# A change to a kernel

A Trainium2 kernel in Tile. Each change is traced through the code before it is run; then its result is given, and at the end why.

## The inputs

From the reference program:

~~~python
D_MODEL = 1024
BATCH = 1
SEQ = 256
DEPTH = 1
CHUNK = 64
Q_BLOCK = 128
EPS = 1e-6
ROPE_THETA = 10000.0
DA_HEADS = 4
DA_HEAD_DIM = 64
DA_V_DIM = 2 * DA_HEAD_DIM
DA_QK_WIDTH = DA_HEADS * 2 * DA_HEAD_DIM
DA_WIDTH = DA_HEADS * DA_V_DIM
HG_HEADS = 4
HG_KEY_DIM = 128
HG_V_DIM = 128
HG_WIDTH = HG_HEADS * HG_KEY_DIM
N_BRANCHES = 2
IN_SPLITS = [DA_QK_WIDTH, DA_QK_WIDTH, DA_WIDTH,
             HG_WIDTH, HG_WIDTH, HG_HEADS * HG_V_DIM, HG_HEADS * HG_V_DIM,
             D_MODEL, D_MODEL]
IN_COLS = sum(IN_SPLITS)
N_EXPERTS = 32
TOP_K = 4
D_EXPERT = D_MODEL
SWIGLU_LIMIT = 7.0
SWIGLU_ALPHA = 1.702
MOE_BLOCK = 256
kernel_name = "hybrid_diffattn_hgrn2_moe_block"
_drawn_inputs = setup_inputs
def setup_inputs(seed: int = 0) -> dict:
    key = jax.random.key(seed)
    ks = jax.random.split(key, 32)
    nrm = lambda k, shape, s: jax.random.normal(k, shape, jnp.float32) * s
    gain = lambda k, shape: 1.0 + 0.05 * jax.random.normal(k, shape, jnp.float32)
    L, D, E = DEPTH, D_MODEL, N_EXPERTS
    return {
        "x": nrm(ks[0], (BATCH, SEQ, D), 1.0),
        "c": nrm(ks[1], (BATCH, D), 1.0),
        "w_mod": nrm(ks[2], (L, D, 6 * D), 0.5 * D ** -0.5),
        "b_mod": nrm(ks[3], (L, 6 * D), 0.02),
        "norm_pre_mix": gain(ks[4], (L, D)),
        "norm_post_mix": gain(ks[5], (L, D)),
        "w_in": nrm(ks[6], (L, D, IN_COLS), D ** -0.5),
        "da_lambda_q1": nrm(ks[7], (L, DA_HEAD_DIM), 0.1),
        "da_lambda_k1": nrm(ks[8], (L, DA_HEAD_DIM), 0.1),
        "da_lambda_q2": nrm(ks[9], (L, DA_HEAD_DIM), 0.1),
        "da_lambda_k2": nrm(ks[10], (L, DA_HEAD_DIM), 0.1),
        "da_subln": gain(ks[11], (L, DA_V_DIM)),
        "hg_lb_logits": nrm(ks[12], (L + 1, HG_WIDTH), 0.1),
        "hg_norm": gain(ks[13], (L, HG_V_DIM)),
        "w_branch_a": nrm(ks[14], (L, DA_WIDTH, D), DA_WIDTH ** -0.5),
        "w_branch_b": nrm(ks[15], (L, HG_HEADS * HG_V_DIM, D), (HG_HEADS * HG_V_DIM) ** -0.5),
        "w_out": nrm(ks[16], (L, D, D), D ** -0.5),
        "norm_pre_ffn": gain(ks[17], (L, D)),
        "norm_post_ffn": gain(ks[18], (L, D)),
        "router_w": nrm(ks[19], (L, D, E), D ** -0.5),
        "router_b": nrm(ks[20], (L, E), 0.01),
        "w_gate_up": nrm(ks[21], (L, E, D, 2 * D_EXPERT), D ** -0.5),
        "b_gate_up": nrm(ks[22], (L, E, 2 * D_EXPERT), 0.02),
        "w_down": nrm(ks[23], (L, E, D_EXPERT, D), D_EXPERT ** -0.5),
        "b_down": nrm(ks[24], (L, E, D), 0.02),
    }
def setup_inputs(seed=0):
    import zlib
    import numpy as np
    out = dict(_drawn_inputs(seed))
    spreads = {}
    factors = {'da_lambda_q1': 2.699,
     'da_lambda_k1': 3.796,
     'da_lambda_q2': 8.0,
     'da_lambda_k2': 7.882,
     'hg_lb_logits': 5.893,
     'norm_post_ffn': 3.997,
     'router_b': 3.634,
     'b_gate_up': 8.0,
     'b_down': 8.0}
    for name, (base, spread) in spreads.items():
        noise = np.random.default_rng([zlib.crc32(name.encode()), seed]).standard_normal(out[name].shape)
        drawn = base * np.exp(spread * noise) if base else spread * noise
        out[name] = __import__('jax').numpy.asarray(drawn.astype(out[name].dtype))
    for name, factor in factors.items():
        out[name] = (out[name] * factor).astype(out[name].dtype)
    return out
~~~

## The kernel

This version passes the check below. Parts that the changes do not touch are left out, as marked.

~~~python
import math
from collections import deque
from contextlib import ExitStack, nullcontext
import numpy as np
import concourse.bass as bass
import concourse.tile as tile
from concourse import mybir
from concourse.masks import make_identity
from concourse._compat import with_exitstack
F32 = mybir.dt.float32
F32R = mybir.dt.float32r
BF16 = mybir.dt.bfloat16
I32 = mybir.dt.int32
AF = mybir.ActivationFunctionType
ALU = mybir.AluOpType
AX = mybir.AxisListType
ET = mybir.EngineType
PSUM = bass.MemoryType.PSUM
P = 128
D = 1024
S = 256
KD = D // P
NT = S // P
NE = 32
TOPK = 4
DFF = 1024
H = 4
EPS = 1e-6
LIMIT = 7.0
ALPHA = 1.702
LAMBDA_INIT = 0.8 - 0.6 * math.exp(0.0)
CH = 64
U = 32
CA = 96
KI = (4, 8)
EB = 2
GB = 4
BIG = 3.0e38
NA = 16
NM = 2
LASTS = 27
NEG = float(np.finfo(np.float32).min)
@with_exitstack
def kernel_body(ctx, tc, a, out):
    nc = tc.nc
    const = ctx.enter_context(tc.tile_pool(name="const", bufs=1, side="left"))
    arena = ctx.enter_context(tc.tile_pool(name="arena", bufs=1, side="left"))
    small = ctx.enter_context(tc.tile_pool(name="small", bufs=4, side="left"))
    lctx = ExitStack()
    late = lctx.enter_context(tc.tile_pool(name="late", bufs=1, side="right"))
    psa = ctx.enter_context(tc.tile_pool(name="psa", bufs=4, space=PSUM))
    psb = ctx.enter_context(tc.tile_pool(name="psb", bufs=2, space=PSUM))
    psc = ctx.enter_context(tc.tile_pool(name="psc", bufs=2, space=PSUM))
    def bank(pool, *shape):
        t = pool.tile([P, 512], F32, name="bank")
        if not shape:
            return t
        if len(shape) == 2:
            return t[:, : shape[0] * shape[1]].rearrange("p (a b) -> p a b", b=shape[1])
        return t[:, : shape[0]]
    piece = lambda i, dt=F32: (arena if i < NA else mo).tile([P, 2048], dt, name="piece", tag=f"ar{i}", bufs=1)
    held = {}
    def ar(i):
        if i not in held:
            held[i] = piece(i)
        return held[i]
    slots = deque()
    def use(*pieces):
        slots.clear()
        slots.extend(pieces)
    def chunk(src, *shape):
        v = part(spot(), 0, *shape)
        nc.sync.dma_start(v, src)
        return v
    def spot():
        slots.rotate(-1)
        return piece(slots[-1])
    def part(t, off, *shape):
        t = ar(t) if isinstance(t, int) else t
        v = t[:, off : off + int(np.prod(shape))]
        if len(shape) == 2:
            return v.rearrange("p (a b) -> p a b", b=shape[1])
        if len(shape) == 3:
            return v.rearrange("p (a b c) -> p a b c", b=shape[1], c=shape[2])
        return v
    ordered = {}
    def seq(engine, f):
        with tc.issue_after(ordered[engine].ins) if engine in ordered else nullcontext():
            ordered[engine] = f()
    V, A, T, G_ = "vector", "scalar", "tensor", "gpsimd"
    now = lambda engine, f: f()
    parts = deque((11, 12, 13))
    def split(v, n, m, order=False):
        hi = late.tile([P, 2048], F32R, name="hi", bufs=3).rearrange("p (a b) -> p a b", b=m)
        (seq if order else now)(A, lambda: nc.scalar.copy(hi, v))
        lo = piece(parts[0], F32R).rearrange("p (a b) -> p a b", b=m)
        parts.rotate(-1)
        (seq if order else now)(V, lambda: nc.vector.tensor_tensor(lo, v, hi.bitcast(F32), ALU.subtract))
        return hi, lo
    def split_between(v, m, before):
        hi = late.tile([P, 2048], F32R, name="hi", bufs=3).rearrange("p (a b) -> p a b", b=m)
        lo = piece(parts[0], F32R).rearrange("p (a b) -> p a b", b=m)
        parts.rotate(-1)
        for i in range(2):
            before(i)
            h = slice(2 * i, 2 * i + 2)
            seq(A, lambda: nc.scalar.copy(hi[:, h], v[:, h]))
            seq(V, lambda: nc.vector.tensor_tensor(lo[:, h], v[:, h], hi[:, h].bitcast(F32), ALU.subtract))
        return hi, lo
    def mm3(out, lhs, rhs, start, stop):
        (ah, al), (bh, bl) = lhs, rhs
        nc.tensor.matmul(out, ah, bh, start=start, stop=False, skip_group_check=True)
        nc.tensor.matmul(out, ah, bl, start=False, stop=False, skip_group_check=True)
        return nc.tensor.matmul(out, al, bh, start=False, stop=stop, skip_group_check=True)
    rows = lambda ap, r0, n: ap[r0 : r0 + n * P, :].rearrange("(k p) n -> p k n", p=P)
    as_rows = lambda ap: ap.rearrange("(r q) -> r q", q=P)
    one_row = lambda ap: ap.rearrange("(o q) -> o q", o=1)
    x = const.tile([P, NT, D], F32, name="x")
    nc.sync.dma_start(x, a["x"].rearrange("(t p) d -> p t d", p=P))
    crow = late.tile([KD, P], F32, name="crow")
    nc.sync.dma_start(crow, as_rows(a["c"]))
    vec = late.tile([P, P], F32, name="vec")
# ... lines 123 to 125 left out
    def mod_loads(h, between=()):
        ws, between = [], list(between)
        for i in range(KD // 2):
            w = part(piece(slots.popleft()), 0, 2, 2, 512)
            for m in range(2):
                nc.sync.dma_start(w[:, m], rows(a["w_mod"], 2 * P * i, 2)[:, :, 512 * (2 * m + h) : 512 * (2 * m + h + 1)])
                for r0, r1, n in between[:2]:
                    nc.sync.dma_start(vec[r0:r1], as_rows(a[n]))
                del between[:2]
            ws.append(w)
        return ws
    use(1, 4, 5, 6)
    mods = mod_loads(0, vec_rows)
    ident = const.tile([P, P], F32, name="ident")
    make_identity(nc, ident)
    mhalf = const.tile([P, 8], F32, name="mhalf")
    nc.gpsimd.memset(mhalf, -0.5)
    ones = late.tile([P, P], F32, name="ones")
    nc.gpsimd.memset(ones, 1.0)
    lower = late.tile([P, P], F32, name="lower")
    nc.gpsimd.affine_select(out=lower, in_=ones, pattern=[[1, P]], compare_op=ALU.is_gt, fill=0.0,
                            base=0, channel_multiplier=-1)
    iota = const.tile([P, S + CA], F32, name="iota")
    nc.gpsimd.iota(iota, pattern=[[1, S + CA]], base=1, channel_multiplier=0, allow_small_or_imprecise_dtypes=True)
    xn2 = const.tile([P, NT, D], F32, name="xn2")
    acc = const.tile([P, NT, D], F32, name="acc")
    gw2 = const.tile([P, KD], F32, name="gw2")
    s2 = late.tile([P, D], F32, name="s2")
    bgu = const.tile([96, 2 * DFF], BF16, name="bgu")
    sel = const.tile([96, NE], BF16, name="sel")
    cols = late.tile([P, P], F32, name="cols")
    modc = const.tile([P, 32], F32, name="modc")
    sa1 = late.tile([P, KD], F32, name="sa1")
    sa2 = const.tile([P, KD], F32, name="sa2")
    posm = const.tile([P, NT, NE], F32, name="posm")
    gates = const.tile([P, NT, NE], F32, name="gates")
    counts = const.tile([1, NE + 1], I32, name="counts")
# ... lines 163 to 167 left out
    def rot(n, *shape):
        t, off, size, bufs = {"t0": (4, 0, 512, 2), "t1": (4, 1024, 512, 2), "t2": (5, 0, 512, 2), "at": (5, 1024, 256, 2)}[n]
        turn[n] = (turn.get(n, -1) + 1) % bufs
        return part(t, off + size * turn[n], *shape)
    def rstd_of(ss, n, dim):
        v = small.tile([P, 8], F32, name="rs_v")[:, :n]
        r = small.tile([P, 8], F32, name="rs_r")[:, :n]
        nc.vector.tensor_scalar(v, ss, 1.0 / dim, EPS, ALU.mult, ALU.add)
        nc.gpsimd.tensor_tensor(r, v, mhalf[:, :n], ALU.pow)
        return r
    def square_mean(junk, v, ms):
        return nc.scalar.activation(junk, v, AF.Square, scale=D**-0.5, accum_out=ms)
    def rstd_of_halves(ms, order=False):
        v = small.tile([P, 1], F32, name="rh_v")
        r = small.tile([P, 1], F32, name="rh_r")
        (seq if order else now)(V, lambda: nc.vector.scalar_tensor_tensor(v, ms[:, 0:1], EPS, ms[:, 1:2], ALU.add, ALU.add))
        nc.gpsimd.tensor_tensor(r, v, mhalf[:, 0:1], ALU.pow)
        return r
    pt = bank(psb, KD)
    nc.tensor.transpose(pt, crow, ident[0:KD, 0:KD])
    csil = late.tile([P, KD], F32, name="csil")
    first = nc.scalar.activation(csil, pt, AF.Sigmoid)
    nc.vector.tensor_tensor(csil, pt, csil, ALU.mult)
    csx = late.tile([P, KD, 32], F32, name="csx")
    nc.vector.tensor_copy(csx, csil.unsqueeze(2).to_broadcast([P, KD, 32]))
    ssx = late.tile([P, NT], F32, name="ssx")
# ... lines 194 to 200 left out
    def mod_part(pm, i, w):
        for j in range(4):
            last = nc.tensor.matmul(pm[32 * j : 32 * j + 32], csx[:, 2 * i + j % 2], w[:, j // 2, j % 2], start=i == 0, stop=i == KD // 2 - 1)
        return last
    def mod_half(h, pm):
        m = late.tile([P, 512], F32, name="modrow")
        seq(A, lambda: nc.scalar.copy(m, pm))
        ptm = bank(psb, 4, P)
        for i in range(4):
            seq(T, lambda: nc.tensor.transpose(ptm[:, i], m[:, i * P : (i + 1) * P], ident))
        src = ptm.rearrange("p i (m k r) -> p k m i r", m=2, k=2)[..., 0]
        of_half = lambda v: v.rearrange("p (m k) -> p m k", m=2)[:, :, 4 * h : 4 * h + 4]
        seq(V, lambda: nc.vector.tensor_tensor(of_half(modc[:, 0:16]), src[:, 0], of_half(b_sh1_sc1), ALU.add))
        seq(V, lambda: nc.vector.tensor_tensor(of_half(modc[:, 0:16]), of_half(modc[:, 0:16]), src[:, 1], ALU.add))
        ks = slice(4 * h, 4 * h + 4)
        seq(V, lambda: nc.vector.scalar_tensor_tensor(sa1[:, ks], sc1[:, ks], 1.0, npm[:, ks], ALU.add, ALU.mult))
    def transposed_cols(src, kp, pool):
        ph = bank(pool, 2, S)
        for k in range(2):
            for t in range(NT):
                nc.tensor.transpose(ph[:, k, t * P : (t + 1) * P], src[:, t, (2 * kp + k) * P : (2 * kp + k + 1) * P], ident)
        return ph
    hTh, hTl = (part(piece(i, F32R), 0, KD, S) for i in (14, 15))
    def normed(kp, ph, engine):
        f = late.tile([P, 512], F32, name="f", bufs=2).rearrange("p (k s) -> p k s", k=2)
        for i in range(2):
            ki = slice(2 * kp + i, 2 * kp + i + 1)
            if engine is A:
                seq(A, lambda: nc.scalar.activation(f[:, i], ph[:, i], AF.Identity, bias=sh1[:, ki], scale=sa1[:, ki]))
            else:
                seq(V, lambda: nc.vector.tensor_scalar(f[:, i], ph[:, i], sa1[:, ki], sh1[:, ki], ALU.mult, ALU.add))
        return f
    def normed_split(kp, f):
        ks = slice(2 * kp, 2 * kp + 2)
        seq(A, lambda: nc.scalar.copy(hTh[:, ks], f))
        seq(V, lambda: nc.vector.tensor_tensor(hTl[:, ks], f, hTh[:, ks].bitcast(F32), ALU.subtract))
    def win_chunk(i, kh):
        return chunk(rows(a["w_in"], 512 * kh, 4)[:, :, 512 * i : 512 * (i + 1)], 4, 512)
    def win_half(i, kh, order=False):
        return split(win_chunk(i, kh), 4, 512, order)
    def win(i, order=False):
        return [win_half(i, kh, order) for kh in range(2)]
    def proj(w):
        pp = [bank(psa) for t in range(NT)]
        for kh, (wh, wl) in enumerate(w):
            for t in range(NT):
                ts = slice(t * P, (t + 1) * P)
                for k in range(4):
                    K = 4 * kh + k
                    mm3(pp[t], (hTh[:, K, ts], hTl[:, K, ts]), (wh[:, k], wl[:, k]), K == 0, K == KD - 1)
        return pp
    def proj_T(pp, kh, w, hs=range(H), ks=range(4)):
        wh, wl = w
        for h in hs:
            hs = slice(h * P, (h + 1) * P)
            for k in ks:
                K = 4 * kh + k
                last = mm3(pp[h // 2][:, h % 2], (wh[:, k, hs], wl[:, k, hs]), (hTh[:, K], hTl[:, K]), K == 0 and h % 2 == 0, K == KD - 1)
        return last
# ... lines 260 to 267 left out
    subs = late.tile([P, 1], F32, name="subs")
    seq(V, lambda: nc.vector.tensor_scalar(subs, cols[:, 88:89], 1.0 - LAMBDA_INIT, None, ALU.mult))
    lbm = late.tile([P, H], F32, name="lbm")
    seq(V, lambda: nc.vector.tensor_tensor(lbm, cols[:, 80:84], cols[:, 84:88], ALU.max))
    lbd = late.tile([P, 2, H], F32, name="lbd")
    seq(V, lambda: nc.vector.tensor_tensor(lbd[:, 0], cols[:, 80:84], lbm, ALU.subtract))
    seq(V, lambda: nc.vector.tensor_tensor(lbd[:, 1], cols[:, 84:88], lbm, ALU.subtract))
    lbe = late.tile([P, 2, H], F32, name="lbe")
    seq(A, lambda: nc.scalar.activation(lbe, lbd, AF.Exp))
    lb = late.tile([P, H], F32, name="lb")
    olb = late.tile([P, H], F32, name="olb")
# ... lines 279 to 311 left out
    lamv = late.tile([P, 4, 64], F32, name="lamv")
    for i, n in enumerate(("da_lambda_q1", "da_lambda_q2", "da_lambda_k1", "da_lambda_k2")):
        nc.sync.dma_start(lamv[:, i], one_row(a[n]).to_broadcast([P, 64]))
    rope = late.tile([P, 2, NT, 64], F32, name="rope")
    nc.sync.dma_start(rope[:, 0], a["rope_cos"].rearrange("(t p) d -> p t d", p=P))
    nc.sync.dma_start(rope[:, 1], a["rope_sin"].rearrange("(t p) d -> p t d", p=P))
    rw = late.tile([P, KD, NE], F32, name="rw")
    nc.sync.dma_start(rw, a["router_w"].rearrange("(k p) e -> p k e", p=P))
    rb = late.tile([P, NE], F32, name="rb")
# ... lines 321 to 323 left out
    selr = late.tile([96, NE], F32, name="selr")
# ... lines 325 to 329 left out
    def vec_sum(c0, rest):
        ga = home("s8", D)
        def step(kk):
            w = chunk(rows(a["w_mod"], kk * 2 * P, 2)[:, :, c0 : c0 + D], 2, D)
            for k in range(2):
                c = csil[:, 2 * kk + k : 2 * kk + k + 1]
                if kk + k:
                    nc.vector.scalar_tensor_tensor(ga, w[:, k], c, ga, ALU.mult, ALU.add)
                else:
                    nc.vector.tensor_scalar(ga, w[:, k], c, None, ALU.mult)
        def last():
            if rest is gate1:
                return gate1(ga)
            pc = bank(psb, KD)
            for k in range(KD):
                nc.tensor.matmul(pc[:, k : k + 1], ga[:, k * P : (k + 1) * P], ones[:, 0:1], start=True, stop=True)
            rest(pc)
        return [lambda kk=kk: step(kk) for kk in range(KD // 2)] + [last]
    def rows_of(v, pool):
        banks = [bank(pool) for n in range(2)]
        for k in range(KD):
            nc.tensor.matmul(banks[k // 4][:, k % 4 * P : (k % 4 + 1) * P], v[:, k : k + 1].to_broadcast([P, P]), ident, start=True, stop=True)
        return banks
    sh2, sc2 = modc[:, 16:24], modc[:, 24:32]
    gw1 = home("s4", D)
    def shift(pc):
        nc.vector.tensor_tensor(sh2, pc, b_sh2, ALU.add)
    def scale(pc):
        nc.vector.tensor_tensor(sc2, pc, b_sc2, ALU.add)
        nc.vector.scalar_tensor_tensor(sa2, sc2, 1.0, npf, ALU.add, ALU.mult)
    def gate2(pc):
        nc.vector.tensor_tensor(gw2, pc, b_g2, ALU.add)
        nc.vector.tensor_tensor(gw2, gw2, npost2, ALU.mult)
    brow = late.tile([P, 512], F32, name="modrow")
    def gate1(ga):
        for n in range(2):
            ns = slice(512 * n, 512 * (n + 1))
            nc.vector.tensor_tensor(ga[32 * n : 32 * n + 1, ns], ga[32 * n : 32 * n + 1, ns], brow[32 * n : 32 * n + 1], ALU.add)
            pg = bank(psb)
            nc.tensor.matmul(pg, ones, ga[:, ns], start=True, stop=True)
            nc.vector.tensor_tensor(gw1[:, ns], pg, gw1[:, ns], ALU.mult)
    def gate1_loads():
        nc.sync.dma_start(gw1, one_row(a["norm_post_mix"]).to_broadcast([P, D]))
        for n in range(2):
            nc.sync.dma_start(brow[32 * n : 32 * n + 1], one_row(a["b_mod"][2 * D + 512 * n : 2 * D + 512 * (n + 1)]))
    side = deque(vec_sum(3 * D, shift) + vec_sum(4 * D, scale) + vec_sum(5 * D, gate2) + vec_sum(2 * D, gate1))
    def aside(n):
        for _ in range(min(n, len(side))):
            side.popleft()()
    def roped(w, dst):
        pp = proj(w)
        for t in range(NT):
# ... lines 382 to 394 left out
    cm = late.tile([P, P], F32, name="cm")
# ... lines 396 to 421 left out
    lamp = late.tile([P, 2, 64], F32, name="lamp")
    nc.vector.tensor_tensor(lamp, lamv[:, 0:2], lamv[:, 2:4], ALU.mult)
    lams = late.tile([P, 4], F32, name="lams")
    nc.vector.tensor_reduce(lams[:, 0:2], lamp, AX.X, ALU.add)
    lame = late.tile([P, 4], F32, name="lame")
    nc.scalar.activation(lame[:, 0:2], lams[:, 0:2], AF.Exp)
    nlam = late.tile([P, 1], F32, name="nlam")
# ... lines 429 to 450 left out
    for t, pp in enumerate(proj(w)):
# ... lines 452 to 458 left out
    AT = home("s0", NT, H, P)
# ... lines 460 to 481 left out
    for t, pp in enumerate(proj(win(2))):
# ... lines 483 to 485 left out
    for b in range(NT):
        nk = (b + 1) * P
        pb = part(2, 0, H, 2 * nk).rearrange("p h (m s) -> p h m s", m=2) if b else home("s6", H, 2 * nk).rearrange("p h (m s) -> p h m s", m=2)
        sm = late.tile([P, H, 2], F32, name=f"sm{b}")
        for hp in range(2):
# ... lines 491 to 495 left out
            for m, ps in enumerate(both):
                nc.vector.memset(ps[0:CH, :, nk - CH : nk], NEG)
                nm = small.tile([P, 2], F32, name="nm")
# ... lines 499 to 503 left out
        ri = late.tile([P, H, 2], F32, name=f"ri{b}")
        nc.vector.reciprocal(ri, sm)
        cf = late.tile([P, H], F32, name=f"cf{b}")
# ... lines 507 to 513 left out
    def head_rstd(src):
        sq5 = rot("t1", 512)
        ss = small.tile([P, H], F32, name="ssb")
        nc.scalar.activation(sq5, src.rearrange("p h v -> p (h v)"), AF.Square)
        nc.vector.tensor_reduce(ss, sq5.rearrange("p (h v) -> p h v", h=H), AX.X, ALU.add)
        return rstd_of(ss, H, P)
# ... lines 520 to 538 left out
    siga, sigb = xn2, acc
    def gate(i, dst, n):
        for t, pp in enumerate(proj(win(i))):
            nc.scalar.activation(dst[:, t, 512 * n : 512 * (n + 1)], pp, AF.Sigmoid)
# ... lines 543 to 561 left out
    def transposed_y(src, i, scale):
        dst = piece(i, F32R)
        dh, dl = part(dst, 0, H, S), part(dst, 1024, H, S)
        for t in range(NT):
# ... lines 566 to 569 left out
            f = late.tile([P, 512], F32, name="f", bufs=2).rearrange("p (h s) -> p h s", h=H)
# ... lines 571 to 605 left out
    for kp in range(KD // 2):
        ph = transposed_cols(mg, kp, psa)
        ks = slice(2 * kp, 2 * kp + 2)
        nc.scalar.copy(mTh[:, ks], ph)
        nc.vector.tensor_tensor(mTl[:, ks], ph, mTh[:, ks].bitcast(F32), ALU.subtract)
    py = [[bank(psa) for n in range(2)] for t in range(NT)]
    junk = lambda: late.tile([P, 512], BF16, name="junk", bufs=2)
    my = late.tile([P, NT, 2], F32, name="my")
    mx = late.tile([P, NT, 2], F32, name="mx")
    def w_out_half(n):
        ns = slice(512 * n, 512 * (n + 1))
        wo = [split(chunk(rows(a["w_out"], 512 * kh, 4)[:, :, ns], 4, 512), 4, 512) for kh in range(2)]
        def times(t, ks):
            ts = slice(t * P, (t + 1) * P)
            for K in ks:
                wh, wl = wo[K // 4]
                last = mm3(py[t][n], (mTh[:, K, ts], mTl[:, K, ts]), (wh[:, K % 4], wl[:, K % 4]), K == 0, K == KD - 1)
            return last
        return times
    def square(t, n):
        return square_mean(junk(), py[t][n], my[:, t, n : n + 1])
    def gated(t, n):
        return nc.vector.tensor_tensor(py[t][n], py[t][n], gw1[:, 512 * n : 512 * (n + 1)], ALU.mult)
    rwm = late.tile([P, KD, NE], F32, name="rwm")
    lg, top = const.tile([P, NT, NE], F32, name="lg"), const.tile([P, NT, 8], F32, name="top")
    mask = const.tile([P, NT, NE], F32, name="mask")
    hT2 = [acc[:, t].rearrange("p (k s) -> p k s", k=KD) for t in range(NT)]
    def router_weights():
        nc.vector.tensor_tensor(rwm, rw, sa2.unsqueeze(2).to_broadcast([P, KD, NE]), ALU.mult)
        pl = bank(psb, NE)
        for k in range(KD):
            nc.tensor.matmul(pl, sh2[:, k : k + 1].to_broadcast([P, P]), rw[:, k], start=k == 0, stop=k == KD - 1)
        nc.vector.tensor_tensor(rb, pl, rb, ALU.add)
    def residual(t, n, r):
        ns = slice(512 * n, 512 * (n + 1))
        seq(V, lambda: nc.vector.scalar_tensor_tensor(x[:, t, ns], py[t][n], r, x[:, t, ns], ALU.mult, ALU.add))
        seq(A, lambda: square_mean(junk(), x[:, t, ns], mx[:, t, n : n + 1]))
    def rstd(ms):
        r = small.tile([P, 1], F32, name="rh_r")
        v = small.tile([P, 1], F32, name="rh_v")
        seq(V, lambda: nc.vector.scalar_tensor_tensor(v, ms[:, 0:1], EPS, ms[:, 1:2], ALU.add, ALU.add))
        nc.gpsimd.tensor_tensor(r, v, mhalf[:, 0:1], ALU.pow)
        return r
    def transposed_x(t, n):
        ph = bank(psc, 4, P)
        for k in range(4):
            seq(T, lambda: nc.tensor.transpose(ph[:, k], x[:, t, (4 * n + k) * P : (4 * n + k + 1) * P], ident))
        return ph
    def logits(t, between=lambda k: None):
        pl = bank(psb, NE)
        for k in range(KD):
            between(k)
            seq(T, lambda: nc.tensor.matmul(pl, hT2[t][:, k], rwm[:, k], start=k == 0, stop=k == KD - 1))
        return pl
    def largest(t, pl, r2):
        seq(V, lambda: nc.vector.scalar_tensor_tensor(lg[:, t], pl, r2, rb, ALU.mult, ALU.add))
        seq(V, lambda: nc.vector.max(top[:, t], lg[:, t]))
        seq(V, lambda: nc.vector.memset(top[:, t, TOPK:8], BIG))
        rep = late.tile([P, NE], F32, name="rep", bufs=2)
        seq(V, lambda: nc.vector.match_replace(rep, top[:, t], lg[:, t], -BIG))
        seq(V, lambda: nc.vector.tensor_tensor(mask[:, t], rep, lg[:, t], ALU.not_equal))
    def slots_of(t):
        pr = bank(psb, NE)
        if t:
            nc.tensor.matmul(pr, ones, mask[:, 0], start=True, stop=False)
        seq(T, lambda: nc.tensor.matmul(pr, lower, mask[:, t], start=t == 0, stop=True))
        return pr
# ... lines 673 to 713 left out
    def count():
        seq(V, lambda: nc.vector.tensor_copy(counts[:, 0:NE], prc[0:1]))
        seq(V, lambda: nc.vector.tensor_reduce(counts[:, NE : NE + 1], prc[0:1], AX.X, ALU.max))
    def softmax():
        for t in range(NT):
            nv = small.tile([P, 1], F32, name="nv")
            nc.vector.tensor_scalar(nv, top[:, t, 0:1], -1.0, None, ALU.mult)
            ex = small.tile([P, NE], F32, name="ex", bufs=2)
            nc.scalar.activation(ex, lg[:, t], AF.Exp, bias=nv)
            nc.vector.tensor_tensor(ex, ex, mask[:, t], ALU.mult)
            gs = small.tile([P, 1], F32, name="gs")
            nc.vector.tensor_reduce(gs, ex, AX.X, ALU.add)
            nc.vector.reciprocal(gs, gs)
            nc.vector.tensor_scalar(gates[:, t], ex, gs, None, ALU.mult)
    for i, t in enumerate((14, 15, 11, 12, 13, 7)):
        slots.insert(2 + i, t)
    lctx.close()
    mo = ctx.enter_context(tc.tile_pool(name="mo", bufs=2, side="right", reuse_waits="tile"))
    for i in range(NM):
        slots.insert(8 + i, NA + i)
    nc.gpsimd.memset(acc, 0.0)
    def down_bias():
        p = spot()[0:NE]
        bdn, gT = part(p, 0, D), part(p, D, S)
        nc.sync.dma_start(bdn, a["b_down"])
        def turn():
            pg = bank(psc, S)
            for t in range(NT):
                last = nc.tensor.transpose(pg[0:NE, t * P : (t + 1) * P], gates[:, t], ident)
            nc.scalar.copy(gT, pg[0:NE])
            return last
        def add(t, n):
            ns = slice(512 * n, 512 * (n + 1))
            pc = bank(psc)
            last = nc.tensor.matmul(pc, gT[:, t * P : (t + 1) * P], bdn[:, ns], start=True, stop=True)
            nc.vector.tensor_tensor(acc[:, t, ns], acc[:, t, ns], pc, ALU.add)
            return last
        return [turn] + [lambda t=t, n=n: add(t, n) for t in range(NT) for n in range(2)]
    def slot_is(oh, t, e0, ne, s0, n):
        return nc.vector.tensor_tensor(oh, iota[:, None, s0 : s0 + n].to_broadcast([P, ne, n]),
                                       posm[:, t, e0 : e0 + ne].unsqueeze(2).to_broadcast([P, ne, n]), ALU.is_equal)
    def onehot(e0, ne, s0, n):
        oh = mo.tile([P, NT, EB, CA], F32, name="oh")
        oh = oh.rearrange("p t e c -> p t (e c)")[:, :, : ne * n].rearrange("p t (e c) -> p t e c", c=n)
        for t in range(NT):
            slot_is(oh[:, t], t, e0, ne, s0, n)
        return oh.rearrange("p t e c -> p t (e c)")
    def gathered(ph, xg, kp, cs):
        k = 2 * kp
        nc.scalar.activation(xg[:, k, cs], ph[:, 0], AF.Identity, bias=sh2[:, k : k + 1], scale=sa2[:, k : k + 1])
        nc.vector.tensor_scalar(xg[:, k + 1, cs], ph[:, 1], sa2[:, k + 1 : k + 2], sh2[:, k + 1 : k + 2], ALU.mult, ALU.add)
    def gather(oh, xg, kp, c0=0, c1=None, pool=psc):
        cs = slice(c0, c1 or oh.shape[2])
        ph = bank(pool, 2, cs.stop - c0)
        for j in range(2):
            k = 2 * kp + j
            for t in range(NT):
                last = nc.tensor.matmul(ph[:, j], xn2[:, t, k * P : (k + 1) * P], oh[:, t, cs], start=t == 0, stop=t == NT - 1)
        gathered(ph, xg, kp, cs)
        return last
    def gather_batch(e0):
        xg = mo.tile([P, KD, EB * CA], F32, name="xg")
        oh = onehot(e0, EB, 0, CA)
        return xg, [lambda kp=kp: gather(oh, xg, kp) for kp in range(KD // 2)]
    def swiglu(g, u, s):
        nc.vector.tensor_scalar(g, g, LIMIT, None, ALU.min)
        nc.scalar.activation(s, g, AF.Sigmoid, scale=ALPHA)
        nc.vector.tensor_scalar(u, u, LIMIT, -LIMIT, ALU.min, ALU.max)
        nc.vector.tensor_tensor(s, g, s, ALU.mult)
        nc.vector.scalar_tensor_tensor(s, u, 1.0, s, ALU.add, ALU.mult)
        return s
    quarter = lambda v, q: v.rearrange("p (h q c) -> p h q c", h=2, q=4)[:, :, q]
    halves = lambda v: v.rearrange("p (h c) -> p h c", h=2)
    def gate_up(e, xg, wg, cnt):
        pp = [bank(psa) for _ in range(CA // U)]
        def bias(u):
            for q in range(4):
                nc.tensor.matmul(halves(pp[u][U * q : U * q + U]), sel[:, e : e + 1].to_broadcast([96, U]), quarter(bgu, q),
                                 start=True, stop=False, skip_group_check=True)
        def some(u, ks):
            for k in ks:
                for q in range(4):
                    last = nc.tensor.matmul(halves(pp[u][U * q : U * q + U]), xg[:, k, U * u : U * u + U], quarter(wg[k][:, 0], q),
                                            start=False, stop=k == KD - 1, skip_group_check=True)
            return last
        bias(0)
        ki = KI[e > 0]
        for kp in range(KD // ki):
            ks = range(ki * kp, ki * kp + ki)
            last = some(0, ks)
            with tc.If(cnt > U):
                if kp == 0:
                    bias(1)
                some(1, ks)
                with tc.If(cnt > 2 * U):
                    if kp == 0:
                        bias(2)
                    some(2, ks)
        return pp
    def transposed(act, at, n, pt=None):
        pt = bank(psb, n, P) if pt is None else pt[:, : n * P].rearrange("p (a b) -> p a b", b=P)
        for j in range(n):
            last = nc.tensor.transpose(pt[:, j], act[:, j * P : (j + 1) * P], ident)
        nc.scalar.copy(at, pt)
        return last
    def down(at, wd):
        py = bank(psb)
        for kk in range(KD):
            q, j = divmod(kk, 2)
            for c in range(4):
                nc.tensor.matmul(py[U * c : U * c + U, 0:256], at[:, j, U * q : U * q + U], wd[kk // 2][:, kk % 2, 256 * c : 256 * (c + 1)],
                                 start=kk == 0, stop=kk == KD - 1, skip_group_check=True)
        return py
    def placed(py, y, r):
        for c in range(4):
            dst, src = y[U * r : U * r + U, 256 * c : 256 * (c + 1)], py[U * c : U * c + U, 0:256]
            nc.vector.tensor_copy(dst, src) if c % 2 else nc.scalar.copy(dst, src)
    def weigh(gd, i, t, s0):
        nc.vector.tensor_scalar(gd, iota[:, None, s0 : s0 + gd.shape[2]].to_broadcast(list(gd.shape)), posm[:, t, i : i + 1], gates[:, t, i : i + 1],
                                ALU.is_equal, ALU.mult)
    def weighted_group(e, gt):
        gd = mo.tile([P, NT, GB, U], F32, name="gd", bufs=1)
        for t in range(NT):
            slot_is(gd[:, t], t, e, GB, 0, U)
            nc.vector.tensor_tensor(gd[:, t], gd[:, t], gates[:, t, e : e + GB].unsqueeze(2).to_broadcast([P, GB, U]), ALU.mult)
        def turn():
            pt = bank(psc, NT, P)
            for t in range(NT):
                last = nc.tensor.transpose(pt[:, t], gd[:, t].rearrange("p z c -> p (z c)"), ident)
            nc.scalar.copy(gt, pt.rearrange("p t s -> p (t s)"))
            return last
        return turn
    def combine_group(gt, y):
        def part(t, n):
            ns = slice(512 * n, 512 * (n + 1))
            pc = bank(psc)
            last = nc.tensor.matmul(pc, gt[:, t * P : (t + 1) * P], y[:, ns], start=True, stop=True)
            nc.vector.tensor_tensor(acc[:, t, ns], acc[:, t, ns], pc, ALU.add)
            return last
        return [lambda t=t, n=n: part(t, n) for t in range(NT) for n in range(2)]
    def more_sum(gto, py):
        yo = mo.tile([P, 256], F32, name="yo", tag="gdo", bufs=1)
        nc.scalar.copy(yo, py[:, 0:256])
        for c in range(4):
            pc = bank((psc, psb)[c % 2], NT, 256)
            for t in range(NT):
                nc.tensor.matmul(pc[:, t], gto[32 * c : 32 * c + 32, t * P : (t + 1) * P], yo[32 * c : 32 * c + 32], start=True, stop=True)
            cs = slice(256 * c, 256 * (c + 1))
            nc.vector.tensor_tensor(acc[:, :, cs], acc[:, :, cs], pc, ALU.add)
    def more_sum_into(fin, gto, py):
        yo = mo.tile([P, KD, EB * CA], F32, name="xg").rearrange("p k c -> p (k c)")[:, :D]
        nc.vector.memset(yo, 0.0)
        for c in range(4):
            nc.scalar.copy(yo[32 * c : 32 * c + 32, 256 * c : 256 * (c + 1)], py[32 * c : 32 * c + 32, 0:256])
        for t in range(NT):
            for n in range(2):
                nc.tensor.matmul(fin[t][n], gto[:, t * P : (t + 1) * P], yo[:, 512 * n : 512 * (n + 1)], start=False, stop=True,
                                 skip_group_check=True)
    def more(e, u, so, wd, fin=None, pt=None):
        ato, gto = mo.tile([P, 2, P], F32, name="ato", bufs=1), mo.tile([P, S], F32, name="gto", bufs=1)
        transposed(so, ato, 2)
        gdo = mo.tile([P, NT, 4, U], F32, name="gdo", bufs=1)
        pt = bank(psc, S) if pt is None else pt[:, :S]
        for t in range(NT):
            weigh(gdo[:, t], e, t, U * u)
            nc.tensor.transpose(pt[:, t * P : (t + 1) * P], gdo[:, t].rearrange("p z c -> p (z c)"), ident)
        nc.scalar.copy(gto, pt)
        py = down(ato, wd)
        more_sum(gto, py) if fin is None else more_sum_into(fin, gto, py)
    def rest_of(e, s0, fin, pp):
        xr = mo.tile([P, KD, EB * CA], F32, name="xg")
        oh = onehot(e, 1, s0, P)
        for kp in range(KD // 2):
            gather(oh, xr, kp, pool=psb)
        wg = [chunk(rows(a["w_gate_up"][e], P * k, 1), 1, 2 * DFF) for k in range(KD)]
        wd = [chunk(rows(a["w_down"][e], 2 * P * i, 2), 2, D) for i in range(4)]
        p = spot()
        at, gt, s = part(p, 0, 2, 4, P), part(p, 2 * 4 * P, S), part(p, 2 * 4 * P + S, 512)
        for h in range(2):
            for i in range(2):
                ns = slice(1024 * i + 512 * h, 1024 * i + 512 * h + 512)
                nc.tensor.matmul(pp[i], sel[:, e : e + 1].to_broadcast([96, P]), bgu[:, ns], start=True, stop=False)
                for k in range(KD):
                    nc.tensor.matmul(pp[i], xr[:, k, :P], wg[k][:, 0, ns], start=False, stop=k == KD - 1)
            transposed(swiglu(*pp, s), at[:, h], 4)
        gd = mo.tile([P, NT, GB, U], F32, name="gd", bufs=1)
        pt = bank(psb, S)
        for t in range(NT):
            gv = gd[:, t].rearrange("p z c -> p (z c)")
            weigh(gv.unsqueeze(1), e, t, s0)
            nc.tensor.transpose(pt[:, t * P : (t + 1) * P], gv, ident)
        nc.scalar.copy(gt, pt)
        for n in range(2):
            ns = slice(512 * n, 512 * (n + 1))
            py = bank(psb)
            for kk in range(KD):
                nc.tensor.matmul(py, at[:, kk // 4, kk % 4], wd[kk // 2][:, kk % 2, ns], start=kk == 0, stop=kk == KD - 1)
            nc.scalar.copy(s, py)
            for t in range(NT):
                nc.tensor.matmul(fin[t][n], gt[:, t * P : (t + 1) * P], s, start=False, stop=True, skip_group_check=True)
    def rare(fin, spare):
        for _ in range(4):
            slots.pop()
        engines = [ET.PE, ET.Activation, ET.DVE, ET.SP]
        with tc.If(nc.values_load(counts[0:1, NE : NE + 1], engines=engines, min_val=0, max_val=S) > CA):
            for e in range(NE):
                cnt = nc.values_load(counts[0:1, e : e + 1], engines=engines, min_val=0, max_val=S)
                with tc.If(cnt > CA):
                    rest_of(e, CA, fin, spare)
                    with tc.If(cnt > CA + P):
                        rest_of(e, CA + P, fin, spare)
    xg = mo.tile([P, KD, EB * CA], F32, name="xg")
    oh = mo.tile([P, NT, EB, CA], F32, name="oh")
# ... lines 927 to 931 left out
    for t in range(NT):
        for k in range(KD):
            seq(T, lambda: nc.tensor.matmul(ph[k // 2][:, k % 2], xn2[:, t, k * P : (k + 1) * P], oh[:, t, 0:CA], start=t == k % 2 == 0,
                                            stop=t == NT - 1, skip_group_check=True))
    for kp in range(KD // 2):
        gathered(ph[kp], xg, kp, slice(0, CA))
    first = [lambda kp=kp: gather(oh, xg, kp, CA) for kp in range(KD // 2)]
    softmax()
    pend = None
    for e in range(NE):
        r = e % GB
        cnt = nc.values_load(counts[0:1, e : e + 1], engines=[ET.PE, ET.Activation, ET.DVE], min_val=0, max_val=S)
        wg = [chunk(rows(a["w_gate_up"][e], P * k, 1), 1, 2 * DFF) for k in range(KD)]
        if e == LASTS:
            w2 = part(piece(slots.popleft()), 0, 2, 512)
            for n, pr in enumerate(rows_of(gw2, psc)):
                nc.scalar.copy(w2[:, n], pr)
        pp = gate_up(e, xg[:, :, e % EB * CA : (e % EB + 1) * CA], wg, cnt)
        act = swiglu(pp[0][:, 0:256], pp[0][:, 256:512], mo.tile([P, 256], F32, name="s", bufs=1))
        fill = []
        if r == 0:
            fill = combine_group(*pend) if pend is not None else []
            gt = mo.tile([P, S], F32, name="gt", bufs=1)
            fill.insert(2, weighted_group(e, gt))
            y = mo.tile([P, D], F32, name="y", bufs=1)
        if e == 0:
            fill += first
        if e % EB == 0:
            xgn, todo = gather_batch(e + EB) if e + EB < NE else (None, [])
            fill += todo[:1]
        elif e < NE - 1:
            fill += todo[1:] + (down_bias() if e == LASTS else [])
        else:
            fin = [[bank(psc), bank(psc)], [bank(psa), bank(psa)]]
            def before(t, n):
                return nc.tensor.matmul(fin[t][n], ident, acc[:, t, 512 * n : 512 * (n + 1)], start=True, stop=False, skip_group_check=True)
            fill = [lambda t=t, n=n: before(t, n) for t in range(NT) for n in range(2)]
        at = mo.tile([P, 2, P], F32, name="actT", bufs=1)
        so = mo.tile([P, 2, 256], F32, name="so", bufs=1)
        wd = [chunk(rows(a["w_down"][e], 2 * P * i, 2), 2, D) for i in range(4)]
        for g in fill:
            g()
        transposed(act, at, 2)
        with tc.If(cnt > U):
            swiglu(pp[1][:, 0:256], pp[1][:, 256:512], so[:, 0])
            with tc.If(cnt > 2 * U):
                swiglu(pp[2][:, 0:256], pp[2][:, 256:512], so[:, 1])
        if e == NE - 1:
            spare = [bank(psa), bank(psa)]
            rare(fin, spare)
        placed(down(at, wd), y, r)
        with tc.If(cnt > U):
            ends = (fin, spare[0]) if e == NE - 1 else ()
            more(e, 1, so[:, 0], wd, *ends)
            with tc.If(cnt > 2 * U):
                more(e, 2, so[:, 1], wd, *ends)
        if e % EB == EB - 1:
            xg = xgn
        if r == GB - 1:
            pend = (gt, y)
    for t in range(NT):
        for n in range(2):
            nc.tensor.matmul(fin[t][n], gt[:, t * P : (t + 1) * P], y[:, 512 * n : 512 * (n + 1)], start=False, stop=True, skip_group_check=True)
    def mean(t):
        sq = mo.tile([P, 512], BF16, name="fsq", tag="oh")
        ss = small.tile([P, 2], F32, name="fss")
        for n in range(2):
            square_mean(sq, fin[t][n], ss[:, n : n + 1])
            seq(V, lambda: nc.vector.tensor_tensor(acc[:, t, 512 * n : 512 * (n + 1)], fin[t][n], w2[:, n], ALU.mult))
            yield
        yield rstd_of_halves(ss, True)
    def finish(t, n, r):
        ns = slice(512 * n, 512 * (n + 1))
        seq(V, lambda: nc.vector.scalar_tensor_tensor(x[:, t, ns], acc[:, t, ns], r, x[:, t, ns], ALU.mult, ALU.add))
        nc.sync.dma_start(out[t * P : (t + 1) * P, ns], x[:, t, ns])
# ... lines 1007 to 1016 left out
def _rope_tables():
    pos = np.arange(S, dtype=np.float32)
    inv = np.float32(10000.0) ** (-np.arange(0, 64, 2, dtype=np.float32) / np.float32(64))
    ang = (pos[:, None] * inv[None, :].astype(np.float32)).astype(np.float32)
    cos, sin = np.cos(ang).astype(np.float32), np.sin(ang).astype(np.float32)
    return np.concatenate([cos, cos], axis=1), np.concatenate([-sin, sin], axis=1)
_SHAPES = {
# ... lines 1024 to 1029 left out
def kernel(**inputs):
# ... lines 1031 to 1037 left out
    for n, v in host.items():
        arrays[f"in_{n}_dram"] = v
        args[n] = nc.dram_tensor(f"in_{n}_dram", v.shape, mybir.dt.from_np(v.dtype), kind="ExternalInput").ap()
    out = nc.dram_tensor("out_0_dram", (S, D), F32, kind="ExternalOutput").ap()
# ... lines 1042 to 1046 left out
~~~

## The check

Each version is built for the chip and then run in the instruction-level simulator with its race detector on. The run must end, and the outputs must be finite and agree with the reference within bounds. A version can fail by a data race, a semaphore race, a deadlock, NaN or inf, wrong values, a read of memory that it has not written, or a refusal by the build. The simulator fills memory that was never written with NaN and refuses most reads of bytes that still belong to an earlier tile. Tile gives a tile its slot at its first write; tiles of one tag take their slots in the order in which the code first writes them, while other ready work may be reordered; a deadlock over slots is found when the kernel is built.

## Change 1, to the kernel above

~~~diff
--- before.py
+++ after.py
@@ -32,9 +32,7 @@
 CH = 64
 U = 32
 CA = 96
-KI = (4, 8)
 EB = 2
-GB = 4
 BIG = 3.0e38
 NA = 16
 NM = 2
@@ -48,9 +46,9 @@
     small = ctx.enter_context(tc.tile_pool(name="small", bufs=4, side="left"))
     lctx = ExitStack()
     late = lctx.enter_context(tc.tile_pool(name="late", bufs=1, side="right"))
-    psa = ctx.enter_context(tc.tile_pool(name="psa", bufs=4, space=PSUM))
     psb = ctx.enter_context(tc.tile_pool(name="psb", bufs=2, space=PSUM))
     psc = ctx.enter_context(tc.tile_pool(name="psc", bufs=2, space=PSUM))
+    psa = lctx.enter_context(tc.tile_pool(name="psa", bufs=4, space=PSUM))
     def bank(pool, *shape):
         t = pool.tile([P, 512], F32, name="bank")
         if not shape:
@@ -729,6 +727,8 @@
         slots.insert(2 + i, t)
     lctx.close()
     mo = ctx.enter_context(tc.tile_pool(name="mo", bufs=2, side="right", reuse_waits="tile"))
+    psd = ctx.enter_context(tc.tile_pool(name="psd", bufs=2, space=PSUM, reuse_waits="tile"))
+    pse = ctx.enter_context(tc.tile_pool(name="pse", bufs=2, space=PSUM, reuse_waits="tile"))
     for i in range(NM):
         slots.insert(8 + i, NA + i)
     nc.gpsimd.memset(acc, 0.0)
@@ -785,7 +785,7 @@
     quarter = lambda v, q: v.rearrange("p (h q c) -> p h q c", h=2, q=4)[:, :, q]
     halves = lambda v: v.rearrange("p (h c) -> p h c", h=2)
     def gate_up(e, xg, wg, cnt):
-        pp = [bank(psa) for _ in range(CA // U)]
+        pp = [bank(psd), bank(psd), bank(pse)]
         def bias(u):
             for q in range(4):
                 nc.tensor.matmul(halves(pp[u][U * q : U * q + U]), sel[:, e : e + 1].to_broadcast([96, U]), quarter(bgu, q),
@@ -793,20 +793,16 @@
         def some(u, ks):
             for k in ks:
                 for q in range(4):
-                    last = nc.tensor.matmul(halves(pp[u][U * q : U * q + U]), xg[:, k, U * u : U * u + U], quarter(wg[k][:, 0], q),
-                                            start=False, stop=k == KD - 1, skip_group_check=True)
-            return last
+                    nc.tensor.matmul(halves(pp[u][U * q : U * q + U]), xg[:, k, U * u : U * u + U], quarter(wg[k][:, 0], q),
+                                     start=False, stop=k == KD - 1, skip_group_check=True)
         bias(0)
-        ki = KI[e > 0]
-        for kp in range(KD // ki):
-            ks = range(ki * kp, ki * kp + ki)
-            last = some(0, ks)
+        bias(1)
+        for ks in (range(4), range(4, KD)):
+            some(0, ks)
             with tc.If(cnt > U):
-                if kp == 0:
-                    bias(1)
                 some(1, ks)
                 with tc.If(cnt > 2 * U):
-                    if kp == 0:
+                    if ks[0] == 0:
                         bias(2)
                     some(2, ks)
         return pp
@@ -816,26 +812,24 @@
             last = nc.tensor.transpose(pt[:, j], act[:, j * P : (j + 1) * P], ident)
         nc.scalar.copy(at, pt)
         return last
-    def down(at, wd):
-        py = bank(psb)
-        for kk in range(KD):
+    def down(at, wd, py, kks, start):
+        for kk in kks:
             q, j = divmod(kk, 2)
             for c in range(4):
-                nc.tensor.matmul(py[U * c : U * c + U, 0:256], at[:, j, U * q : U * q + U], wd[kk // 2][:, kk % 2, 256 * c : 256 * (c + 1)],
-                                 start=kk == 0, stop=kk == KD - 1, skip_group_check=True)
-        return py
+                nc.tensor.matmul(py[U * c : U * c + U], at[:, j, U * q : U * q + U], wd[kk // 2][:, kk % 2, 256 * c : 256 * (c + 1)],
+                                 start=start and kk == 0, stop=kk == KD - 1, skip_group_check=True)
     def placed(py, y, r):
         for c in range(4):
-            dst, src = y[U * r : U * r + U, 256 * c : 256 * (c + 1)], py[U * c : U * c + U, 0:256]
+            dst, src = y[U * r : U * r + U, 256 * c : 256 * (c + 1)], py[U * c : U * c + U]
             nc.vector.tensor_copy(dst, src) if c % 2 else nc.scalar.copy(dst, src)
     def weigh(gd, i, t, s0):
         nc.vector.tensor_scalar(gd, iota[:, None, s0 : s0 + gd.shape[2]].to_broadcast(list(gd.shape)), posm[:, t, i : i + 1], gates[:, t, i : i + 1],
                                 ALU.is_equal, ALU.mult)
-    def weighted_group(e, gt):
-        gd = mo.tile([P, NT, GB, U], F32, name="gd", bufs=1)
+    def weighted_pair(e, gt):
+        gd = mo.tile([P, NT, EB, 2 * U], F32, name="gd", bufs=1)
         for t in range(NT):
-            slot_is(gd[:, t], t, e, GB, 0, U)
-            nc.vector.tensor_tensor(gd[:, t], gd[:, t], gates[:, t, e : e + GB].unsqueeze(2).to_broadcast([P, GB, U]), ALU.mult)
+            slot_is(gd[:, t], t, e, EB, 0, 2 * U)
+            nc.vector.tensor_tensor(gd[:, t], gd[:, t], gates[:, t, e : e + EB].unsqueeze(2).to_broadcast([P, EB, 2 * U]), ALU.mult)
         def turn():
             pt = bank(psc, NT, P)
             for t in range(NT):
@@ -843,7 +837,7 @@
             nc.scalar.copy(gt, pt.rearrange("p t s -> p (t s)"))
             return last
         return turn
-    def combine_group(gt, y):
+    def combine_pair(gt, y):
         def part(t, n):
             ns = slice(512 * n, 512 * (n + 1))
             pc = bank(psc)
@@ -853,7 +847,7 @@
         return [lambda t=t, n=n: part(t, n) for t in range(NT) for n in range(2)]
     def more_sum(gto, py):
         yo = mo.tile([P, 256], F32, name="yo", tag="gdo", bufs=1)
-        nc.scalar.copy(yo, py[:, 0:256])
+        nc.scalar.copy(yo, py)
         for c in range(4):
             pc = bank((psc, psb)[c % 2], NT, 256)
             for t in range(NT):
@@ -864,7 +858,7 @@
         yo = mo.tile([P, KD, EB * CA], F32, name="xg").rearrange("p k c -> p (k c)")[:, :D]
         nc.vector.memset(yo, 0.0)
         for c in range(4):
-            nc.scalar.copy(yo[32 * c : 32 * c + 32, 256 * c : 256 * (c + 1)], py[32 * c : 32 * c + 32, 0:256])
+            nc.scalar.copy(yo[32 * c : 32 * c + 32, 256 * c : 256 * (c + 1)], py[32 * c : 32 * c + 32])
         for t in range(NT):
             for n in range(2):
                 nc.tensor.matmul(fin[t][n], gto[:, t * P : (t + 1) * P], yo[:, 512 * n : 512 * (n + 1)], start=False, stop=True,
@@ -878,7 +872,8 @@
             weigh(gdo[:, t], e, t, U * u)
             nc.tensor.transpose(pt[:, t * P : (t + 1) * P], gdo[:, t].rearrange("p z c -> p (z c)"), ident)
         nc.scalar.copy(gto, pt)
-        py = down(ato, wd)
+        py = bank(psb, 2, 256)[:, 0]
+        down(ato, wd, py, range(KD), True)
         more_sum(gto, py) if fin is None else more_sum_into(fin, gto, py)
     def rest_of(e, s0, fin, pp):
         xr = mo.tile([P, KD, EB * CA], F32, name="xg")
@@ -896,7 +891,7 @@
                 for k in range(KD):
                     nc.tensor.matmul(pp[i], xr[:, k, :P], wg[k][:, 0, ns], start=False, stop=k == KD - 1)
             transposed(swiglu(*pp, s), at[:, h], 4)
-        gd = mo.tile([P, NT, GB, U], F32, name="gd", bufs=1)
+        gd = mo.tile([P, NT, EB, 2 * U], F32, name="gd", bufs=1)
         pt = bank(psb, S)
         for t in range(NT):
             gv = gd[:, t].rearrange("p z c -> p (z c)")
@@ -939,56 +934,58 @@
     softmax()
     pend = None
     for e in range(NE):
-        r = e % GB
+        j = e % EB
         cnt = nc.values_load(counts[0:1, e : e + 1], engines=[ET.PE, ET.Activation, ET.DVE], min_val=0, max_val=S)
         wg = [chunk(rows(a["w_gate_up"][e], P * k, 1), 1, 2 * DFF) for k in range(KD)]
         if e == LASTS:
             w2 = part(piece(slots.popleft()), 0, 2, 512)
             for n, pr in enumerate(rows_of(gw2, psc)):
                 nc.scalar.copy(w2[:, n], pr)
-        pp = gate_up(e, xg[:, :, e % EB * CA : (e % EB + 1) * CA], wg, cnt)
-        act = swiglu(pp[0][:, 0:256], pp[0][:, 256:512], mo.tile([P, 256], F32, name="s", bufs=1))
+        pp = gate_up(e, xg[:, :, j * CA : (j + 1) * CA], wg, cnt)
+        act = mo.tile([P, 2, 256], F32, name="s", bufs=1)
+        for u in range(2):
+            swiglu(pp[u][:, 0:256], pp[u][:, 256:512], act[:, u])
+        wd = [chunk(rows(a["w_down"][e], 2 * P * i, 2), 2, D) for i in range(4)]
         fill = []
-        if r == 0:
-            fill = combine_group(*pend) if pend is not None else []
+        if j == 0:
+            fill = combine_pair(*pend) if pend is not None else []
             gt = mo.tile([P, S], F32, name="gt", bufs=1)
-            fill.insert(2, weighted_group(e, gt))
+            fill.insert(2, weighted_pair(e, gt))
             y = mo.tile([P, D], F32, name="y", bufs=1)
-        if e == 0:
-            fill += first
-        if e % EB == 0:
+            if e == 0:
+                fill += first
             xgn, todo = gather_batch(e + EB) if e + EB < NE else (None, [])
             fill += todo[:1]
         elif e < NE - 1:
-            fill += todo[1:] + (down_bias() if e == LASTS else [])
+            fill = todo[1:] + (down_bias() if e == LASTS else [])
         else:
-            fin = [[bank(psc), bank(psc)], [bank(psa), bank(psa)]]
+            fin = [[bank(psc), bank(psc)], [bank(pse), bank(pse)]]
             def before(t, n):
                 return nc.tensor.matmul(fin[t][n], ident, acc[:, t, 512 * n : 512 * (n + 1)], start=True, stop=False, skip_group_check=True)
             fill = [lambda t=t, n=n: before(t, n) for t in range(NT) for n in range(2)]
-        at = mo.tile([P, 2, P], F32, name="actT", bufs=1)
-        so = mo.tile([P, 2, 256], F32, name="so", bufs=1)
-        wd = [chunk(rows(a["w_down"][e], 2 * P * i, 2), 2, D) for i in range(4)]
         for g in fill:
             g()
-        transposed(act, at, 2)
+        at = [mo.tile([P, 2, P], F32, name=f"at{u}", bufs=1) for u in range(2)]
+        for u in range(2):
+            transposed(act[:, u], at[u], 2)
+        py = bank(psb, 2, 256)
+        down(at[0], wd, py[:, 0], range(KD), True)
+        down(at[1], wd, py[:, 1], range(1), False)
         with tc.If(cnt > U):
-            swiglu(pp[1][:, 0:256], pp[1][:, 256:512], so[:, 0])
-            with tc.If(cnt > 2 * U):
-                swiglu(pp[2][:, 0:256], pp[2][:, 256:512], so[:, 1])
+            down(at[1], wd, py[:, 1], range(1, KD), False)
+        for u in range(2):
+            placed(py[:, u], y, 2 * j + u)
+        ends = ()
         if e == NE - 1:
-            spare = [bank(psa), bank(psa)]
+            spare = [bank(psd), bank(psd)]
             rare(fin, spare)
-        placed(down(at, wd), y, r)
-        with tc.If(cnt > U):
-            ends = (fin, spare[0]) if e == NE - 1 else ()
-            more(e, 1, so[:, 0], wd, *ends)
-            with tc.If(cnt > 2 * U):
-                more(e, 2, so[:, 1], wd, *ends)
-        if e % EB == EB - 1:
-            xg = xgn
-        if r == GB - 1:
-            pend = (gt, y)
+            ends = fin, spare[0]
+        with tc.If(cnt > 2 * U):
+            so = mo.tile([P, 256], F32, name="so", bufs=1)
+            more(e, 2, swiglu(pp[2][:, 0:256], pp[2][:, 256:512], so), wd, *ends)
+        if j == EB - 1:
+            xg, pend = xgn, (gt, y)
+    gt, y = pend
     for t in range(NT):
         for n in range(2):
             nc.tensor.matmul(fin[t][n], gt[:, t * P : (t + 1) * P], y[:, 512 * n : 512 * (n + 1)], start=False, stop=True, skip_group_check=True)
~~~

### Trace

1. The diff, in order.
- Constants `KI` and `GB` go.
- `psa` (4 PSUM banks) moves into `lctx`, opened last.
- After `lctx.close()`, pools `psd` (2 banks) and `pse` (2 banks) open.
- `gate_up`: `pp = [bank(psd), bank(psd), bank(pse)]`; `bias(1)` is unconditional; K runs in two halves.
- `down` takes `py`, a kk range and a `start`; `placed` and `more_sum*` read 256-wide views.
- `weighted_pair` and `combine_pair`: `gd` is [P, NT, 2, 64].
- `more` gets its own half bank from `psb`; `rest_of` changes only the `gd` shape.
- Main loop: `act` holds two units, `at0`/`at1` replace `actT`, `wd` loads earlier, `fin[1]` takes two `pse` banks, `spare` takes two `psd` banks, unit 2's swiglu moves behind `rare`.

2. PSUM count. Early: psb 2 + psc 2 + psa 4 = 8 banks. Late: psb 2 + psc 2 + psd 2 + pse 2 = 8. `psa` is the last PSUM pool opened, so closing it frees the top of that space. Printed code after the close no longer names `psa`. The lines that define `ph` just before the loop are left out; which pools they use is not judged. The count closes at eight.

3. Does the unconditional unit 1 read unwritten bytes when cnt <= 32? `bias(1)` writes all four 32-partition quadrants and all 512 columns of `pp[1]` with `start=True`, so `swiglu(pp[1]...)` reads finite bias values. `act[:, 1]` and `at[1]` are then written. Next, `down(at[1], wd, py[:, 1], range(1), False)` runs kk = 0 over the four quadrants, covering columns 256:512. All of `py` is written before `placed`.

4. Do those writes overwrite or accumulate? `down(at[0], ..., True)` at kk = 0 issues `start=True` in each quadrant. By the Trainium skill's PSUM page, this clears the bits of the whole 2 KiB bank on that quadrant. The bits of columns 256:512 are therefore clear, the first write of `py[:, 1]` in each quadrant overwrites, and kk = 1..7 accumulate. PE matmuls complete in program order. With cnt <= 32 the result is a meaningless but finite partial sum. It lands in y rows whose `gt` weights are zero, because no token has a position in slots 33..64. Correct.

5. Row order. `placed(py[:, u], y, 2 * j + u)` writes rows 64j + 32u + slot. `gd[:, t].rearrange("p z c -> p (z c)")` with z = 2, c = 64 gives row 64z + slot after the transpose. They agree. In `down`, kk = 2q + j reads `at[:, j, 32q:32q+32]`, matching d_ff index 256q + 128j of `quarter`. In `more(e, 2, ...)`, `weigh` starts at 64 and covers 64..95, the third unit. No slot is counted twice.

6. SBUF pieces. `s` grows by 1 KiB, `at0` + `at1` exceed `actT` by 1 KiB, `so` shrinks by 1 KiB: +1 KiB per partition. The total cannot be formed and the growth is small. At e = 31 the last four `spot()` calls are `wd`'s, so `rare`'s four `slots.pop()` still take out `wd`'s pieces. That holds.

7. `psb` in a middle trip: two transposes `pt`, each freed by its scalar copy, then `py`, freed by `placed`. `more` takes its banks after `placed` in code order. With two slots this drains. `gt` has bufs=1 and `fill.insert(2, ...)` puts the new copy ahead of two old `combine_pair` reads in code. Those reads need only old `gt`, old `y` and a `psc` bank, so they can run while the copy waits. No cycle there.

8. `psd` and `pse` in trips 0, 1 and a middle trip. Each expert takes two `psd` banks, both last read by the two unconditional swiglu calls, so the next expert can have them. Each expert takes one `pse` bank for `pp[2]`, first written by `bias(2)` in `gate_up` and last read by `swiglu(pp[2][:, 0:256], pp[2][:, 256:512], so)` in the closing `If(cnt > 2 * U)`. One live tile, at most two during handover: fits.

9. `pse` in the last trip, e = 31. Is there room for three tiles? First writes in code order are:
- `pp[2]` of expert 31, in `gate_up`;
- `fin[1][0]`, by `before(1, 0)` in `fill`;
- `fin[1][1]`, by `before(1, 1)` in `fill`.

Expert 30's `pp[2]` is gone once its closing If is done, so one slot holds expert 31's `pp[2]` and the other goes to `fin[1][0]`. `fin[1][1]` needs a third bank or the release of `pp[2]`.

10. Can `pp[2]` be released first? Its last reader is the swiglu in the closing If. That If also calls `more(e, 2, ..., wd, *ends)` with `ends = fin, spare[0]`. There `more_sum_into` executes `nc.tensor.matmul(fin[t][n], ..., start=False, ...)` for every t and n, `fin[1][1]` included. An If is scheduled as a discrete unit, so its swiglu cannot be lifted out. The block must follow `before(1, 1)`, since it accumulates on what that matmul wrote. But `before(1, 1)` waits for the slot that only this block releases.

11. Could another order escape? `rare(fin, spare)` also writes `fin[1][1]` and stands before the If, adding a second path in the same direction. Writing `fin` before `pp[2]` is not open either: tiles of one tag get first writes in code order, and `pp[2]` comes first. A small runtime cnt does not help, since Tile places slots over the whole program, both branches included.

12. Why the old code did not meet this: `psa` had four slots, with `pp` three and `fin` two. The swiglu of units 1 and 2 stood in an If before `rare` that did not touch `fin`. `fin[1][1]` took the slot of `pp[0]`, and `spare` took those of `pp[1]` and `pp[2]`. Both the move of that swiglu and the two-slot pool break this.

13. The remaining place: `spare` takes two `psd` slots, freed by the two swiglu calls of expert 31 before `rare`. It closes.

14. Weighing. Values, bits and rows hold. The `pse` cycle at e = 31 is certain on every schedule: three tiles must be live in two banks, with the release behind the waiter. The forecast is a slot deadlock found while the kernel is built. The unseen `ph` lines leave a small chance of an earlier refusal.

Verdict before the run: it deadlocks (chance of passing: 6 in 100).

### Result

The version deadlocked.

~~~text
DeadlockException: Deadlock detected!
Tile bank_12957 (needed by I-12961, InstMatmult from kernel.py::964) is waiting for a slot of tag 'bank' (without tag= or offset=, a tile's tag is its name) of pool 'pse' (bufs=2); all of that tag's slots are held by bank_12822, bank_12956.
If the tiles on a line above must be live at the same time, raise bufs= for their tag or give some of them another tag.
  line 1039, in kernel: with _tile.TileContext(nc) as tc:
~~~

## Trying a fix

Steps 9 and 10 found this fault. `bank_12957`, needed by the matmul at line 964, is `fin[1][1]`; of the two `pse` slots, `bank_12822` is `pp[2]` of expert 31 and `bank_12956` is `fin[1][0]`. The repair must release `pp[2]` before `fill`, independently of `fin`.

~~~diff
--- before.py
+++ after.py
@@ -946,4 +946,7 @@
         for u in range(2):
             swiglu(pp[u][:, 0:256], pp[u][:, 256:512], act[:, u])
+        so = mo.tile([P, 256], F32, name="so", bufs=1)
+        with tc.If(cnt > 2 * U):
+            swiglu(pp[2][:, 0:256], pp[2][:, 256:512], so)
         wd = [chunk(rows(a["w_down"][e], 2 * P * i, 2), 2, D) for i in range(4)]
         fill = []
@@ -982,6 +985,5 @@
             ends = fin, spare[0]
         with tc.If(cnt > 2 * U):
-            so = mo.tile([P, 256], F32, name="so", bufs=1)
-            more(e, 2, swiglu(pp[2][:, 0:256], pp[2][:, 256:512], so), wd, *ends)
+            more(e, 2, so, wd, *ends)
         if j == EB - 1:
             xg, pend = xgn, (gt, y)
~~~

The new If touches only `pp[2]` and `so`, so it can end before any `fin` write. Expert 31 then has both `pse` slots for `fin[1]`, while `spare` takes the two `psd` slots freed by `act`. `so` stays 1 KiB with one slot, now live from the new If to `more`; its next write follows that read in code. The risk left is a later fault that the deadlock hid, in `rare` or the tail. Chance of passing: 85 in 100.

The patched version passed the check.

The run confirms that the patch cures the build deadlock and that nothing it hid fails the check; the patched version was not run on a chip. "must release `pp[2]` before `fill`" is too strong: moving `fin[1][1]` to another pool with a free slot would also end the cycle. The patch gives up part of the change, the late `swiglu` of unit 2, and adds one more If per expert. No other printed place needs mending.

## Why change 1 failed

The rule comes from code plus message: the tiles of one tag that must be live together may not exceed `bufs`, and a release may not stand behind the write that waits for it. An If counts as one unit, so each read in it shares every wait of that unit. Before the change, `fin[1]` took the fourth slot of `psa` and the slot of `pp[0]`, which an unconditional swiglu frees, and the If with the other swiglu calls never touched `fin`.

On a chip. The build stops while the instructions are being ordered, so no program exists and nothing reaches a chip.

The trace in hindsight. The forecast was right. Steps 9 and 10 decided it, and both hold: the count of tiles against slots, and the reader that shares an If with an accumulation on `fin`. Steps 2 and 14 left the unseen lines around `ph` open; the patched version keeps the printed pool setup, so its pass settles that doubt for the check. Step 11 relied on slots being placed for both branches whatever the runtime count, and the failure at build time agrees.

To carry over. When tiles move to a tag with fewer slots, or a tile's last read moves into a later If, count the tiles of that tag first written before the release, and check whether the If touches, or must follow work on, a tile still waiting for a slot of the same tag and pool.
